# A change to a kernel

A Trainium2 kernel in raw Bass. Each change is traced through the code before it is run; then its result is given, and at the end why.

## The inputs

From the reference program:

~~~python
D_MODEL = 2048
BATCH = 1
SEQ = 256
DEPTH = 1
CHUNK = 64
N_META = 16
ATT_HEADS = 16
ATT_HEAD_DIM = 128
ATT_WIDTH = ATT_HEADS * ATT_HEAD_DIM
CONV_WIDTH = D_MODEL
CONV_GROUPS = 16
CONV_K = 3
Q_BLOCK = 128
EPS = 1e-6
_IN_SIZES = (ATT_WIDTH, ATT_WIDTH, ATT_WIDTH, ATT_HEADS, ATT_WIDTH,
             CONV_WIDTH, CONV_WIDTH, CONV_WIDTH, CONV_WIDTH, D_MODEL, D_MODEL)
N_IN = 4 * ATT_WIDTH + ATT_HEADS + 4 * CONV_WIDTH + 2 * D_MODEL
kernel_name = "fox_shortconv_gated_hybrid_block"
_drawn_inputs = setup_inputs
def setup_inputs(seed: int = 0) -> dict:
    key = jax.random.key(seed)
    ks = jax.random.split(key, 11)
    f32 = jnp.float32
    x = jax.random.normal(ks[0], (BATCH, SEQ, D_MODEL), f32)
    meta_tokens = jax.random.normal(ks[1], (N_META, D_MODEL), f32)
    norm_gain = 1.0 + 0.01 * jax.random.normal(ks[2], (DEPTH, D_MODEL), f32)
    w_in = jax.random.normal(ks[3], (DEPTH, D_MODEL, N_IN), f32) * D_MODEL ** -0.5
    b_f = (jnp.linspace(1.0, 6.0, ATT_HEADS, dtype=f32)[None, :]
           + 0.1 * jax.random.normal(ks[4], (DEPTH, ATT_HEADS), f32))
    conv_w = jax.random.normal(ks[5], (DEPTH, CONV_K, CONV_WIDTH), f32) * CONV_K ** -0.5
    w_att_o = jax.random.normal(ks[6], (DEPTH, ATT_WIDTH, D_MODEL), f32) * ATT_WIDTH ** -0.5
    w_conv_o = jax.random.normal(ks[7], (DEPTH, CONV_WIDTH, D_MODEL), f32) * CONV_WIDTH ** -0.5
    w_out = jax.random.normal(ks[8], (DEPTH, D_MODEL, D_MODEL), f32) * D_MODEL ** -0.5
    final_gain = 1.0 + 0.01 * jax.random.normal(ks[9], (D_MODEL,), f32)
    return {"x": x, "meta_tokens": meta_tokens, "norm_gain": norm_gain, "w_in": w_in,
            "b_f": b_f, "conv_w": conv_w, "w_att_o": w_att_o, "w_conv_o": w_conv_o,
            "w_out": w_out, "final_gain": final_gain}
def setup_inputs(seed=0):
    import zlib
    import numpy as np
    out = dict(_drawn_inputs(seed))
    spreads = {}
    factors = {}
    for name, (base, spread) in spreads.items():
        noise = np.random.default_rng([zlib.crc32(name.encode()), seed]).standard_normal(out[name].shape)
        drawn = base * np.exp(spread * noise) if base else spread * noise
        out[name] = __import__('jax').numpy.asarray(drawn.astype(out[name].dtype))
    for name, factor in factors.items():
        out[name] = (out[name] * factor).astype(out[name].dtype)
    return out
~~~

## The kernel

This version passes the check below. Parts that the changes do not touch are left out, as marked.

~~~python
from contextlib import ExitStack
import concourse.bass as bass
from concourse import mybir
F32 = mybir.dt.float32
F32R = mybir.dt.float32r
ALU = mybir.AluOpType
ACT = mybir.ActivationFunctionType
AX = mybir.AxisListType
P = 128
D = 2048
SEQ = 256
META = 16
TOK = META + SEQ
HEADS = 16
DH = 128
TAPS = 3
EPS = 1e-6
SCALE = DH ** -0.5
NEG = -1e30
KT = D // P
PAIRS = KT // 2
# ... lines 22 to 26 left out
UNIT = 1024
RAW, RING, LEAD = 4, 8, 5
UK = 4
PER = KT // UK
N_CONV, N_F, N_MERGE, N_ATT, N_OUT = 4 * PER, 2, 2 * PER, 4 * PER, 2 * KT
U_CONV = 0
U_F = U_CONV + N_CONV * PAIRS
U_MC = U_F + N_F
U_ATT = U_MC + N_MERGE * PAIRS
U_MA = U_ATT + N_ATT * PAIRS
U_OUT = U_MA + N_MERGE * PAIRS
UNITS = U_OUT + N_OUT
OUT_STEP = 8
OUT_K = OUT_STEP // 2
# ... lines 41 to 46 stand in the diff
FREE_B = FREE_A
FREE_C = {"conv": 1, "f": 1 + PAIRS, "att": 2 + PAIRS, "out": 2 + 3 * PAIRS}
FREE_E = {"conv": 1, "att": 1 + PAIRS, "out": 1 + 3 * PAIRS}
def hybrid_block(nc, x, meta_tokens, norm_gain, w_in, b_f, conv_w, w_att_o, w_conv_o, w_out,
                 final_gain, neg_c_dram, out):
    at, end = {}, {}
    base = (nc.sbuf_base + 31) // 32 * 32
# ... lines 54 to 57 left out
        end[name] = base
# ... lines 59 to 66 left out
    def place(reg, name, shape, dtype=F32):
        t = nc.alloc_sbuf_tensor_at(name, shape, dtype, offset=at[reg])
        size = 4
        for s in shape[1:]:
            size *= s
        at[reg] += (size + 31) // 32 * 32
        assert at[reg] <= end[reg], name
        return t
    misc = lambda name, shape, dtype=F32: place("misc", name, shape, dtype)
    ident = misc("ident", [P, P])
    chan_rows = misc("chan_rows", [(TAPS + 1) * KT, P])
    chan = misc("chan", [P, TAPS + 1, KT])
    bf = misc("bf", [HEADS, 1])
    mask = misc("mask", [P, SC])
# ... lines 81 to 86 stand in the diff
    meta_sumsq = misc("meta_sumsq", [META, 1])
    y_sumsq = misc("y_sumsq", [P, 8])
# ... lines 89 to 95 left out
    rden = misc("rden", [P, 2, 2])
# ... lines 97 to 101 left out
    meta_nat = place("o", "meta_nat", [META, D])
    square = place("m", "square", [P, 2, D])
# ... lines 104 to 113 stand in the diff
    conv = [place("m", f"conv{j}", [P, 2, SEQ]) for j in range(TAPS)]
    conv_gated = place("m", "conv_gated", [P, 2, SEQ])
# ... lines 116 to 126 left out
    bias = place("m", "bias", [P, 2, SC])
    k_hi = place("m", "k_hi", [P, 2, TOK], F32R)
    k_lo = place("m", "k_lo", [P, 2, TOK], F32R)
# ... lines 130 to 142 stand in the diff
    at["h"], at["o"], at["p"] = h_at, o_at, p_at
    x_res = place("h", "x_res", [P, 2, D])
# ... lines 145 to 149 left out
    with ExitStack() as ctx:
        ps = ctx.enter_context(nc.psum_tensor("ps", [P, 8, 512], F32))
        sem = lambda name: ctx.enter_context(nc.semaphore(name))
# ... lines 153 to 160 left out
        w_used = sem("w_used")
        free = {A: sem("free_a"), B: sem("free_b"), C: sem("free_c"), E: sem("free_e")}
        consts = sem("consts")
        ones_made = sem("ones_made")
        ss_act, ss_dve = sem("ss_act"), sem("ss_dve")
        var_done, rstd_done = sem("var_done"), sem("rstd_done")
        normed = [sem(f"normed{t}") for t in range(3)]
        chan_t, chan_done = sem("chan_t"), sem("chan_done")
        h_turned, h_rounded, h_split = sem("h_turned"), sem("h_rounded"), sem("h_split")
        conv_step, conv_sig = sem("conv_step"), sem("conv_sig")
# ... lines 171 to 176 stand in the diff
        att_step, z_exp = sem("att_step"), sem("z_exp")
        merge_step, m_rounded, m_split = sem("merge_step"), sem("m_rounded"), sem("m_split")
        y_ready = sem("y_ready")
        x_res_landed, gain_landed = sem("x_res_landed"), sem("gain_landed")
        y_added, y_ss, y_gained, y_var, y_rstd = (
            sem("y_added"), sem("y_ss"), sem("y_gained"), sem("y_var"), sem("y_rstd"))
# ... lines 183 to 190 stand in the diff
        Y_LAST = (1, 4)
        def h_bank(k):
            return 2 + k % 6
        def count(i, per, c):
            return c if i is None else i * per + c
        @block.sync
        def _(sp):
            def load(i, per, c, src, k=UK):
                sp.wait_ge(w_split, count(i, per, c + 1))
# ... lines 200 to 233 left out
            for t in range(2):
                for side, n, cols in ((0, 2 * t + 1, slice(0, HALF)), (1, t + 1, slice(UNIT, D)),
                                      (0, 2 * t + 2, slice(HALF, UNIT))):
                    sp.wait_ge(y_scaled[side], n)
                    sp.dma_start(out[t * P:(t + 1) * P, cols], y[:, t, cols]).then_inc(stored, 16)
            sp.wait_ge(stored, 6 * 16)
        @block.gpsimd
        def _(pool):
# ... lines 242 to 250 stand in the diff
                                    compare_op=ALU.is_ge, fill=NEG, base=K0, channel_multiplier=1
                                    ).then_inc(consts, 1)
# ... lines 253 to 270 left out
        def _(act):
# ... lines 272 to 278 left out
            for t in range(2):
                for c in range(2):
                    cols = slice(c * D // 2, (c + 1) * D // 2)
                    act.wait_ge(x_landed[t][c], 16)
                    nc.scalar.activation(square[:, t, cols], x_nat[:, t, cols], ACT.Square,
                                         accum_out=sumsq[:, t, c:c + 1]).then_inc(ss_act, 1)
            round_unit(None, 0, 0)
# ... lines 286 to 292 stand in the diff
            for n in range(PER + 1, LEAD + 1):
                round_unit(None, 0, n)
            with act.Fori(0, PAIRS) as i:
                for j in range(1, N_CONV + 1):
                    round_unit(i, N_CONV, U_CONV + j + LEAD)
# ... lines 298 to 307 stand in the diff
            nc.scalar.activation(f_e[:], f_na[:], ACT.Exp).then_inc(f_act, 1)
            act.wait_ge(f_act, 1)
            nc.scalar.activation(f_l[:], f_e[:], ACT.Ln, bias=1.0).then_inc(f_act, 1)
            act.wait_ge(f_dve, 4)
            act.dma_start(neg_c_dram, neg_c[:]).then_inc(c_stored, 16)
            with act.Fori(0, PAIRS) as i:
# ... lines 314 to 322 stand in the diff
                    round_unit(i, N_ATT, U_ATT + j + LEAD)
                    if j == 2:
                        act.wait_ge(bias_made, count(i, 1, 1))
# ... lines 326 to 336 stand in the diff
                        act.wait_ge(att_step, count(i, ATT_STEPS, 2))
                        for b in range(2):
                            for t, keys in enumerate((slice(0, K0), slice(K0, SC))):
                                last = nc.scalar.activation(probs[:, b, keys], probs[:, b, keys], ACT.Exp,
                                                            bias=nmax[:, b, t:t + 1],
                                                            accum_out=den[:, b, t:t + 1])
# ... lines 343 to 368 stand in the diff
                for j in range(RING):
                    round_unit(i, RING, U_OUT + 1 + LEAD + j)
# ... lines 371 to 382 left out
        def _(dve):
            def split_unit(i, per, c):
# ... lines 385 to 390 stand in the diff
            nc.vector.tensor_tensor_reduce(out=square_meta[:], in0=meta_nat[:], in1=meta_nat[:], scale=1.0,
                                           scalar=0.0, op0=ALU.mult, op1=ALU.add,
                                           accum_out=meta_sumsq[:]).then_inc(ss_dve, 1)
            dve.wait_ge(ss_dve, 1)
            nc.vector.tensor_scalar(var[0:META, 2:3], meta_sumsq[:], 1.0 / D, EPS, ALU.mult,
                                    ALU.add).then_inc(var_done, 1)
# ... lines 397 to 415 left out
            dve.wait_ge(chan_done, 1)
            for k in range(KT):
# ... lines 418 to 425 stand in the diff
                dve.sem_inc(free[bank], 1)
            for n in range(KT // UK, LEAD + 1):
                split_unit(None, 0, n)
            with dve.Fori(0, PAIRS) as i:
                def step(n):
                    dve.wait_ge(conv_step, count(i, CONV_STEPS, n))
                for j in range(1, N_CONV + 1):
                    split_unit(i, N_CONV, U_CONV + j + LEAD)
                    if j == 2 * PER:
# ... lines 435 to 439 left out
                        for tap in range(TAPS):
                            if tap > 0:
                                step(tap)
                            for b in range(2):
                                w = chan[:, tap, bass.ds(i * 2 + b, 1)]
                                shifted = cu[:, b, tap:tap + SEQ]
                                if tap == 0:
                                    last = nc.vector.tensor_scalar(conv[0][:, b, :], shifted, w, None, ALU.mult)
                                else:
                                    last = nc.vector.scalar_tensor_tensor(
                                        out=conv[tap][:, b, :], in0=shifted, scalar=w,
                                        in1=conv[tap - 1][:, b, :], op0=ALU.mult, op1=ALU.add)
# ... lines 452 to 469 stand in the diff
            dve.wait_ge(w_used, RING + U_F + N_F)
            dve.wait_ge(bf_landed, 16)
            nc.vector.tensor_scalar(f_x[:], ps[0:HEADS, C, 0:TOK], bf[:], None, ALU.add
                                    ).then_inc(free[C], 1)
            dve.wait_ge(free[C], FREE_C["f"] + 1)
# ... lines 475 to 480 left out
            nc.vector.tensor_tensor(f_nlog[:], f_l[:], f_mn[:], ALU.subtract).then_inc(f_dve, 1)
            dve.wait_ge(f_dve, 3)
            nc.vector.tensor_tensor_scan(out=neg_c[:], data0=f_one[:], data1=f_nlog[:], initial=0.0,
                                         op0=ALU.mult, op1=ALU.add).then_inc(f_dve, 1)
# ... lines 485 to 494 stand in the diff
                for j in range(1, N_ATT + 1):
                    split_unit(i, N_ATT, U_ATT + j + LEAD)
                    if j == PER:
                        dve.wait_ge(kq_rounded, count(i, 2, 1))
# ... lines 499 to 519 stand in the diff
                        nc.vector.tensor_reduce(smax[:, :, 0], probs[:, :, 0:K0], AX.X, ALU.max)
                        nc.vector.tensor_reduce(smax[:, :, 1], probs[:, :, K0:SC], AX.X, ALU.max
                                                ).then_inc(att_step, 1)
                        step(1)
                        nc.vector.tensor_scalar(nmax[:], smax[:], -1.0, None, ALU.mult).then_inc(att_step, 1)
                    if j == 12:
                        dve.wait_ge(exp_done, count(i, 1, 1))
                        nc.vector.reciprocal(rden[:], den[:]).then_inc(att_step, 1)
                        step(3)
                        for b in range(2):
                            for t, keys in enumerate((slice(0, K0), slice(K0, SC))):
                                last = nc.vector.tensor_scalar(probs[:, b, keys], probs[:, b, keys],
                                                               rden[:, b, t:t + 1], None, ALU.mult)
# ... lines 533 to 565 stand in the diff
                nc.vector.tensor_tensor(m_lo[:, bass.ds(i * 2, 2), :], prod2[:],
                                        m_hi[:, bass.ds(i * 2, 2), :].bitcast(F32), ALU.subtract
                                        ).then_inc(m_split, 1)
            rest = UNITS - (U_OUT + 1 + LEAD)
# ... lines 570 to 576 left out
            for n, (t, cols) in enumerate(Y_PIECES):
# ... lines 578 to 594 left out
                last.then_inc(y_var, 1)
                if n in Y_LAST:
                    dve.wait_ge(y_gained, n + 1)
                    dve.wait_ge(y_rstd, t + 1)
                    nc.vector.tensor_scalar(y[:, t, UNIT:D], y_gain[:, t, UNIT:D], rstd[:, t:t + 1], None, ALU.mult
# ... lines 600 to 606 stand in the diff
                cols = part.stop - part.start
                for kk in range(k_in):
                    k = kt0 + kk
                    if before:
# ... lines 611 to 620 stand in the diff
                        after(k)
            def product(dst, a_hi, a_lo, b_hi, b_lo, start=True, stop=True):
# ... lines 623 to 628 stand in the diff
            rows = (TAPS + 1) * KT
            nc.tensor.transpose(ps[:, 0, 0:rows], chan_rows[:], ident[0:rows, 0:rows]).then_inc(chan_t, 1)
            pe.wait_ge(chan_done, 1)
            def turn(k):
# ... lines 633 to 643 left out
                last.then_inc(h_turned, 1)
            def conv_pair(i, first):
                for j in range(first, N_CONV):
                    bank = (A, B, C, E)[j // PER]
                    if j % PER == 0:
# ... lines 649 to 655 stand in the diff
                def before(k):
                    pe.wait_ge(h_split, k + 1)
# ... lines 658 to 687 stand in the diff
                                                  (slice(P, 2 * P), slice(0, TOK), slice(K0, SC))):
                                last = product(ps[:, C + b, dst], q_hi[:, b, qs], q_lo[:, b, qs],
                                               k_hi[:, b, keys], k_lo[:, b, keys])
                        last.then_inc(s_done, 1)
                    if j == 12:
# ... lines 693 to 702 stand in the diff
                        pe.wait_ge(free[C], count(i, 2, FREE_C["att"] + 1))
                        for b in range(2):
# ... lines 705 to 729 stand in the diff
                    bank = (A, B)[j // PER]
                    if j % PER == 0:
# ... lines 732 to 739 stand in the diff
                last = product(ps[:, OUT_BANK[c] + 2 * t + q, :], m_hi[:, k, toks], m_lo[:, k, toks],
                               w_hi[:, slot, w], w_lo[:, slot, w], start=(k == 0), stop=(k == KT - 1))
                if k == KT - 1:
                    last.then_inc(y_ready, 1)
# ... lines 744 to 786 left out
~~~

## The check

Each version is built for the chip and then run in the instruction-level simulator with its race detector on. The run must end, and the outputs must be finite and agree with the reference within bounds. A version can fail by a data race, a semaphore race, a deadlock, NaN or inf, wrong values, a read of memory that it has not written, or a refusal by the build. The simulator fills memory that was never written with NaN and refuses most reads of bytes that still belong to an earlier tile.

## Change 1, to the kernel above

~~~diff
--- before.py
+++ after.py
@@ -41,6 +41,8 @@
 HALF = 512
 K0 = META + P
 SC = K0 + TOK
+TAIL = 2 * META
+HI, LO = 0, 1
 OUT_BANK = (4, 0)
 A, B, C, E = 0, 2, 4, 6
 FREE_A = {"conv": 1, "mc": 1 + PAIRS, "att": 1 + 2 * PAIRS, "ma": 1 + 4 * PAIRS, "out": 1 + 5 * PAIRS}
@@ -81,6 +83,8 @@
     gate = misc("gate", [P, 2, SEQ])
     prod = misc("prod", [P, 2, SEQ])
     prod2 = misc("prod2", [P, 2, SEQ])
+    joined = misc("joined", [P, 2, SEQ])
+    tail_row = misc("tail_row", [2 * META, 2])
     sumsq = misc("sumsq", [P, 2, 2])
     sums = misc("sums", [P, 2])
     warm_up = misc("warm_up", [P, 4])
@@ -104,10 +108,8 @@
     p_at = at["p"]
     square_meta = place("p", "square_meta", [META, D])
     at["o"], at["m"], at["p"] = o_at, m_at, p_at
-    h_hi = place("h", "h_hi", [P, KT, TOK], F32R)
-    h_lo = place("h", "h_lo", [P, KT, TOK], F32R)
-    o_hi = place("o", "o_hi", [P, KT, SEQ], F32R)
-    o_lo = place("o", "o_lo", [P, KT, SEQ], F32R)
+    h = place("h", "h", [P, 2, KT, TOK], F32R)
+    o = place("o", "o", [P, 2, KT, SEQ], F32R)
     partial = place("p", "partial", [P, KT, SEQ])
     u_sb = place("m", "u_sb", [P, 2, CONV_TOK])
     cu = place("m", "cu", [P, 2, CONV_TOK])
@@ -130,13 +132,13 @@
     q_hi = place("m", "q_hi", [P, 2, SEQ], F32R)
     q_lo = place("m", "q_lo", [P, 2, SEQ], F32R)
     v_t = place("m", "v_t", [P, 2, TOK])
-    v_hi = place("m", "v_hi", [P, 2, 3 * P], F32R)
-    v_lo = place("m", "v_lo", [P, 2, 3 * P], F32R)
-    probs = place("m", "probs", [P, 2, SC])
-    p_hi = place("m", "p_hi", [P, 2, 3 * P], F32R)
-    p_lo = place("m", "p_lo", [P, 2, 3 * P], F32R)
-    tail_hi = place("m", "tail_hi", [META, 2, 2 * META], F32R)
-    tail_lo = place("m", "tail_lo", [META, 2, 2 * META], F32R)
+    v_hi = place("m", "v_hi", [P, 2, 2 * P], F32R)
+    v_lo = place("m", "v_lo", [P, 2, 2 * P], F32R)
+    probs_flat = place("m", "probs", [P, SC + K0 - META + 2 * TOK])
+    probs = probs_flat[:, 0:2 * SC].rearrange("q (b k) -> q b k", k=SC)
+    probs_t = place("m", "probs_t", [P, 2, 2, 3 * P], F32R)
+    v_tail = place("m", "v_tail", [3 * TAIL, 2, P], F32R)
+    p_tail = place("m", "p_tail", [3 * TAIL, 2, 2, META], F32R)
     at["m"] = m_at
     m_hi = place("m", "m_hi", [P, KT, SEQ], F32R)
     m_lo = place("m", "m_lo", [P, KT, SEQ], F32R)
@@ -171,6 +173,7 @@
         o_rounded, o_split = sem("o_rounded"), sem("o_split")
         f_dve, f_act, c_stored = sem("f_dve"), sem("f_act"), sem("c_stored")
         bias_landed, bias_made = sem("bias_landed"), sem("bias_made")
+        q_split, gate_ready, mc_step = sem("q_split"), sem("gate_ready"), sem("mc_step")
         kq_rounded, v_rounded, p_rounded = sem("kq_rounded"), sem("v_rounded"), sem("p_rounded")
         s_done, exp_done, v_turned, p_turned, pv_done = (
             sem("s_done"), sem("exp_done"), sem("v_turned"), sem("p_turned"), sem("pv_done"))
@@ -183,8 +186,9 @@
         y_scaled = [sem("y_scaled_left"), sem("y_scaled_right")]
         stored = sem("stored")
         block = ctx.enter_context(nc.Block())
-        CONV_STEPS = 4
-        ATT_STEPS = 6
+        CONV_STEPS = 6
+        ATT_STEPS = 8
+        MERGE_STEPS = 2
         Y_PIECES = [(0, slice(0, UNIT)), (0, slice(UNIT, D)),
                     (1, slice(0, UNIT)), (1, slice(UNIT, UNIT + HALF)), (1, slice(UNIT + HALF, D))]
         Y_READY = (2, 4, 6, 7, 8)
@@ -242,9 +246,14 @@
             nc.gpsimd.memset(ident[:], 1.0).then_inc(ones_made, 1)
             nc.gpsimd.memset(mask[:], 0.0).then_inc(ones_made, 1)
             nc.gpsimd.memset(minus_half[:], -0.5).then_inc(ones_made, 1)
-            pool.wait_ge(ones_made, 3)
+            nc.gpsimd.memset(tail_row[:], 1.0).then_inc(ones_made, 1)
+            pool.wait_ge(ones_made, 4)
             nc.gpsimd.affine_select(out=ident[:], in_=ident[:], pattern=[[-1, P]], compare_op=ALU.is_equal,
                                     fill=0.0, base=0, channel_multiplier=1).then_inc(consts, 1)
+            nc.gpsimd.affine_select(out=tail_row[:, 0:1], in_=tail_row[:, 0:1], pattern=[[1, 1]],
+                                    compare_op=ALU.is_ge, fill=0.0, base=META - 1, channel_multiplier=-1)
+            nc.gpsimd.affine_select(out=tail_row[:, 1:2], in_=tail_row[:, 1:2], pattern=[[1, 1]],
+                                    compare_op=ALU.is_ge, fill=0.0, base=-META, channel_multiplier=1)
             nc.gpsimd.affine_select(out=mask[:, 0:K0], in_=mask[:, 0:K0], pattern=[[-1, K0]],
                                     compare_op=ALU.is_ge, fill=NEG, base=META, channel_multiplier=1)
             nc.gpsimd.affine_select(out=mask[:, K0:SC], in_=mask[:, K0:SC], pattern=[[-1, TOK]],
@@ -286,7 +295,7 @@
             act.wait_ge(chan_done, 1)
             for k in range(KT):
                 act.wait_ge(h_turned, k + 1)
-                nc.scalar.activation(h_hi[:, k, :], ps[:, h_bank(k), 0:TOK], ACT.Copy,
+                nc.scalar.activation(h[:, HI, k, :], ps[:, h_bank(k), 0:TOK], ACT.Copy,
                                      scale=chan[:, TAPS, k:k + 1]).then_inc(h_rounded, 1)
                 if k % UK == UK - 1:
                     round_unit(None, 0, k // UK + 1)
@@ -298,10 +307,10 @@
                     if j == PER:
                         act.wait_ge(w_used, count(i, N_CONV, RING + U_CONV + j))
                         nc.scalar.copy(u_sb[:], ps[:, A:A + 2, 0:CONV_TOK]).then_inc(free[A], 1)
-                act.wait_ge(w_used, count(i, N_CONV, RING + U_CONV + N_CONV))
-                nc.scalar.activation(gate[:], ps[:, E:E + 2, 0:SEQ], ACT.Sigmoid).then_inc(conv_sig, 1)
-                act.wait_ge(conv_step, count(i, CONV_STEPS, 4))
-                nc.scalar.copy(o_hi[:, bass.ds(i * 2, 2), :], prod2[:]).then_inc(o_rounded, 1)
+                act.wait_ge(free[E], count(i, 1, FREE_E["conv"] + 1))
+                nc.scalar.activation(gate[:], joined[:], ACT.Sigmoid).then_inc(conv_sig, 1)
+                act.wait_ge(conv_step, count(i, CONV_STEPS, 6))
+                nc.scalar.copy(o[:, HI, bass.ds(i * 2, 2), :], prod2[:]).then_inc(o_rounded, 1)
             for j in range(1, N_F + 1):
                 round_unit(None, 0, U_F + j + LEAD)
             act.wait_ge(f_dve, 1)
@@ -314,9 +323,8 @@
                 for j in range(1, N_MERGE + 1):
                     round_unit(i, N_MERGE, U_MC + j + LEAD)
                     if j == PER:
-                        act.wait_ge(w_used, count(i, N_MERGE, RING + U_MC + j))
-                        act.wait_ge(free[B], count(i, 1, FREE_B["mc"]))
-                        nc.scalar.activation(gate[:], ps[:, A:A + 2, 0:SEQ], ACT.Sigmoid).then_inc(free[A], 1)
+                        act.wait_ge(free[A], count(i, 1, FREE_A["mc"] + 1))
+                        nc.scalar.activation(gate[:], joined[:], ACT.Sigmoid).then_inc(gate_ready, 1)
             act.wait_ge(c_stored, 16)
             with act.Fori(0, PAIRS) as i:
                 for j in range(1, N_ATT + 1):
@@ -326,11 +334,14 @@
                         act.dma_start(neg_cb[:], neg_c_dram[bass.ds(i * 2, 2), :].partition_broadcast(P)
                                       ).then_inc(bias_landed, 16)
                     if j in (PER, 2 * PER, 3 * PER):
-                        act.wait_ge(w_used, count(i, N_ATT, RING + U_ATT + j))
+                        if j == 2 * PER:
+                            act.wait_ge(free[B], count(i, 2, FREE_B["att"] + 1))
+                        else:
+                            act.wait_ge(w_used, count(i, N_ATT, RING + U_ATT + j))
                         if j == PER:
                             nc.scalar.copy(k_hi[:], ps[:, A:A + 2, 0:TOK]).then_inc(kq_rounded, 1)
                         elif j == 2 * PER:
-                            nc.scalar.copy(q_hi[:], ps[:, B:B + 2, 0:SEQ]).then_inc(kq_rounded, 1)
+                            nc.scalar.copy(q_hi[:], joined[:]).then_inc(kq_rounded, 1)
                         else:
                             nc.scalar.copy(v_t[:], ps[:, A:A + 2, 0:TOK]).then_inc(free[A], 1)
                     if j == 11:
@@ -343,26 +354,30 @@
                         last.then_inc(exp_done, 1)
                     if j == 14:
                         act.wait_ge(v_turned, count(i, 1, 1))
-                        nc.scalar.copy(v_hi[:, :, 0:2 * P], ps[:, E:E + 2, 0:2 * P])
-                        nc.scalar.copy(v_hi[0:META, :, 2 * P:3 * P], ps[0:META, E:E + 2, 2 * P:3 * P]
-                                       ).then_inc(v_rounded, 1)
+                        nc.scalar.copy(v_hi[:], ps[:, E:E + 2, 0:2 * P])
+                        for rows in (slice(0, TAIL), slice(TAIL, 2 * TAIL)):
+                            last = nc.scalar.copy(v_tail[rows, :, :], ps[0:TAIL, E:E + 2, 2 * P:3 * P])
+                        last.then_inc(v_rounded, 1)
                     if j == 15:
                         act.wait_ge(p_turned, count(i, 1, 1))
-                        nc.scalar.copy(p_hi[:], ps[:, C:C + 2, 0:3 * P])
-                        nc.scalar.copy(tail_hi[:], ps[0:META, C:C + 2, 3 * P:3 * P + 2 * META]
-                                       ).then_inc(p_rounded, 1)
-                act.wait_ge(w_used, count(i, N_ATT, RING + U_ATT + N_ATT))
-                nc.scalar.activation(gate[:], ps[:, B:B + 2, 0:SEQ], ACT.Exp, scale=-1.0).then_inc(z_exp, 1)
-                act.wait_ge(free[E], count(i, 2, FREE_E["att"] + 2))
-                nc.scalar.copy(o_hi[:, bass.ds(i * 2, 2), :], prod2[:]).then_inc(o_rounded, 1)
+                        nc.scalar.copy(probs_t[:, HI, :, :], ps[:, C:C + 2, 0:3 * P])
+                        for rows in (slice(0, TAIL), slice(2 * TAIL, 3 * TAIL)):
+                            for t in range(2):
+                                last = nc.scalar.activation(p_tail[rows, :, t, :],
+                                                            ps[0:TAIL, C:C + 2, 3 * P:3 * P + META],
+                                                            ACT.Copy, scale=tail_row[:, t:t + 1])
+                        last.then_inc(p_rounded, 1)
+                act.wait_ge(free[B], count(i, 2, FREE_B["att"] + 2))
+                nc.scalar.activation(gate[:], joined[:], ACT.Exp, scale=-1.0).then_inc(z_exp, 1)
+                act.wait_ge(att_step, count(i, ATT_STEPS, ATT_STEPS))
+                nc.scalar.copy(o[:, HI, bass.ds(i * 2, 2), :], prod2[:]).then_inc(o_rounded, 1)
             with act.Fori(0, PAIRS) as i:
                 for j in range(1, N_MERGE + 1):
                     round_unit(i, N_MERGE, U_MA + j + LEAD)
                     if j == PER:
-                        act.wait_ge(w_used, count(i, N_MERGE, RING + U_MA + j))
-                        act.wait_ge(free[B], count(i, 1, FREE_B["ma"]))
-                        nc.scalar.activation(gate[:], ps[:, A:A + 2, 0:SEQ], ACT.Sigmoid).then_inc(free[A], 1)
-                act.wait_ge(merge_step, count(i, 1, 1))
+                        act.wait_ge(free[A], count(i, 1, FREE_A["ma"] + 1))
+                        nc.scalar.activation(gate[:], joined[:], ACT.Sigmoid).then_inc(gate_ready, 1)
+                act.wait_ge(merge_step, count(i, MERGE_STEPS, 2))
                 nc.scalar.copy(m_hi[:, bass.ds(i * 2, 2), :], prod2[:]).then_inc(m_rounded, 1)
             rest = UNITS - (U_OUT + 1 + LEAD)
             with act.Fori(0, rest // RING) as i:
@@ -385,6 +400,9 @@
                 dve.wait_ge(w_rounded, count(i, per, c + 1))
                 nc.vector.tensor_tensor(w_lo[:, c % RING, :], w_raw[:, c % RAW, :],
                                         w_hi[:, c % RING, :].bitcast(F32), ALU.subtract).then_inc(w_split, 1)
+            def join(bank, dst):
+                nc.vector.tensor_reduce(dst[:], ps[:, bank:bank + 2, :].rearrange("p b (s n) -> p b n s", n=SEQ),
+                                        AX.X, ALU.add).then_inc(free[bank], 1)
             dve.sem_inc(w_split, RAW)
             dve.sem_inc(w_used, RING)
             dve.wait_ge(meta_landed, 16)
@@ -418,8 +436,8 @@
                 if k % 4 == 0:
                     split_unit(None, 0, k // 4)
                 dve.wait_ge(h_rounded, k + 1)
-                nc.vector.scalar_tensor_tensor(out=h_lo[:, k, :], in0=ps[:, h_bank(k), 0:TOK],
-                                               scalar=chan[:, TAPS, k:k + 1], in1=h_hi[:, k, :].bitcast(F32),
+                nc.vector.scalar_tensor_tensor(out=h[:, LO, k, :], in0=ps[:, h_bank(k), 0:TOK],
+                                               scalar=chan[:, TAPS, k:k + 1], in1=h[:, HI, k, :].bitcast(F32),
                                                op0=ALU.mult, op1=ALU.subtract).then_inc(h_split, 1)
             dve.wait_ge(h_split, KT)
             for bank in (A, B, C, E):
@@ -452,18 +470,22 @@
                             last.then_inc(conv_step, 1)
                     if j == 3 * PER:
                         dve.wait_ge(w_used, count(i, N_CONV, RING + U_CONV + j))
+                        join(C, joined)
+                        dve.wait_ge(free[C], count(i, 1, FREE_C["conv"] + 1))
                         step(3)
-                        nc.vector.tensor_tensor(conv_gated[:], ps[:, C:C + 2, 0:SEQ], conv[TAPS - 1][:], ALU.mult
-                                                ).then_inc(free[C], 1)
+                        nc.vector.tensor_tensor(conv_gated[:], joined[:], conv[TAPS - 1][:], ALU.mult
+                                                ).then_inc(conv_step, 1)
+                dve.wait_ge(w_used, count(i, N_CONV, RING + U_CONV + N_CONV))
+                step(4)
+                join(E, joined)
+                dve.wait_ge(free[E], count(i, 1, FREE_E["conv"] + 1))
                 dve.wait_ge(conv_sig, count(i, 1, 1))
-                nc.vector.tensor_tensor(prod[:], ps[:, E:E + 2, 0:SEQ], gate[:], ALU.mult
-                                        ).then_inc(free[E], 1)
-                dve.wait_ge(free[C], count(i, 1, FREE_C["conv"] + 1))
-                dve.wait_ge(free[E], count(i, 1, FREE_E["conv"] + 1))
+                nc.vector.tensor_tensor(prod[:], joined[:], gate[:], ALU.mult).then_inc(conv_step, 1)
+                step(5)
                 nc.vector.tensor_tensor(prod2[:], prod[:], conv_gated[:], ALU.mult).then_inc(conv_step, 1)
                 dve.wait_ge(o_rounded, count(i, 1, 1))
-                nc.vector.tensor_tensor(o_lo[:, bass.ds(i * 2, 2), :], prod2[:],
-                                        o_hi[:, bass.ds(i * 2, 2), :].bitcast(F32), ALU.subtract
+                nc.vector.tensor_tensor(o[:, LO, bass.ds(i * 2, 2), :], prod2[:],
+                                        o[:, HI, bass.ds(i * 2, 2), :].bitcast(F32), ALU.subtract
                                         ).then_inc(o_split, 1)
             for j in range(1, N_F + 1):
                 split_unit(None, 0, U_F + j + LEAD)
@@ -485,10 +507,15 @@
             with dve.Fori(0, PAIRS) as i:
                 for j in range(1, N_MERGE + 1):
                     split_unit(i, N_MERGE, U_MC + j + LEAD)
+                    if j == PER:
+                        dve.wait_ge(w_used, count(i, N_MERGE, RING + U_MC + j))
+                        join(A, joined)
                 dve.wait_ge(w_used, count(i, N_MERGE, RING + U_MC + N_MERGE))
-                dve.wait_ge(free[A], count(i, 1, FREE_A["mc"] + 1))
-                nc.vector.tensor_tensor(partial[:, bass.ds(i * 2, 2), :], ps[:, B:B + 2, 0:SEQ], gate[:], ALU.mult
-                                        ).then_inc(free[B], 1)
+                dve.wait_ge(gate_ready, count(i, 1, 1))
+                join(B, joined)
+                dve.wait_ge(free[B], count(i, 1, FREE_B["mc"] + 1))
+                nc.vector.tensor_tensor(partial[:, bass.ds(i * 2, 2), :], joined[:], gate[:], ALU.mult
+                                        ).then_inc(mc_step, 1)
             with dve.Fori(0, PAIRS) as i:
                 def step(n):
                     dve.wait_ge(att_step, count(i, ATT_STEPS, n))
@@ -499,21 +526,22 @@
                         nc.vector.tensor_tensor(k_lo[:], ps[:, A:A + 2, 0:TOK], k_hi[:].bitcast(F32), ALU.subtract
                                                 ).then_inc(free[A], 1)
                     if j == 2 * PER:
+                        dve.wait_ge(w_used, count(i, N_ATT, RING + U_ATT + j))
+                        join(B, joined)
+                        dve.wait_ge(free[B], count(i, 2, FREE_B["att"] + 1))
                         dve.wait_ge(kq_rounded, count(i, 2, 2))
-                        nc.vector.tensor_tensor(q_lo[:], ps[:, B:B + 2, 0:SEQ], q_hi[:].bitcast(F32), ALU.subtract
-                                                ).then_inc(free[B], 1)
+                        nc.vector.tensor_tensor(q_lo[:], joined[:], q_hi[:].bitcast(F32), ALU.subtract
+                                                ).then_inc(q_split, 1)
                     if j == 14:
                         dve.wait_ge(v_rounded, count(i, 1, 1))
-                        nc.vector.tensor_tensor(v_lo[:, :, 0:2 * P], ps[:, E:E + 2, 0:2 * P],
-                                                v_hi[:, :, 0:2 * P].bitcast(F32), ALU.subtract)
-                        rest = slice(2 * P, 3 * P)
-                        nc.vector.tensor_tensor(v_lo[0:META, :, rest], ps[0:META, E:E + 2, rest],
-                                                v_hi[0:META, :, rest].bitcast(F32), ALU.subtract
+                        nc.vector.tensor_tensor(v_lo[:], ps[:, E:E + 2, 0:2 * P], v_hi[:].bitcast(F32), ALU.subtract)
+                        nc.vector.tensor_tensor(v_tail[2 * TAIL:3 * TAIL, :, :], ps[0:TAIL, E:E + 2, 2 * P:3 * P],
+                                                v_tail[0:TAIL, :, :].bitcast(F32), ALU.subtract
                                                 ).then_inc(free[E], 1)
                     if j == 10:
                         dve.wait_ge(s_done, count(i, 1, 1))
                         dve.wait_ge(bias_made, count(i, 1, 2))
-                        nc.vector.scalar_tensor_tensor(out=probs[:], in0=ps[:, C:C + 2, 0:SC], scalar=SCALE,
+                        nc.vector.scalar_tensor_tensor(out=probs, in0=ps[:, C:C + 2, 0:SC], scalar=SCALE,
                                                        in1=bias[:], op0=ALU.mult, op1=ALU.add
                                                        ).then_inc(free[C], 1)
                         dve.wait_ge(free[C], count(i, 2, FREE_C["att"] + 1))
@@ -533,33 +561,45 @@
                         last.then_inc(att_step, 1)
                     if j == 15:
                         dve.wait_ge(p_rounded, count(i, 1, 1))
-                        nc.vector.tensor_tensor(p_lo[:], ps[:, C:C + 2, 0:3 * P], p_hi[:].bitcast(F32),
-                                                ALU.subtract)
-                        nc.vector.tensor_tensor(tail_lo[:], ps[0:META, C:C + 2, 3 * P:3 * P + 2 * META],
-                                                tail_hi[:].bitcast(F32), ALU.subtract).then_inc(free[C], 1)
+                        nc.vector.tensor_tensor(probs_t[:, LO, :, :], ps[:, C:C + 2, 0:3 * P],
+                                                probs_t[:, HI, :, :].bitcast(F32), ALU.subtract)
+                        for t in range(2):
+                            last = nc.vector.scalar_tensor_tensor(
+                                out=p_tail[TAIL:2 * TAIL, :, t, :], in0=ps[0:TAIL, C:C + 2, 3 * P:3 * P + META],
+                                scalar=tail_row[:, t:t + 1], in1=p_tail[0:TAIL, :, t, :].bitcast(F32),
+                                op0=ALU.mult, op1=ALU.subtract)
+                        last.then_inc(free[C], 1)
+                dve.wait_ge(w_used, count(i, N_ATT, RING + U_ATT + N_ATT))
+                join(B, joined)
                 dve.wait_ge(z_exp, count(i, 1, 1))
                 nc.vector.tensor_scalar(prod[:], gate[:], 1.0, None, ALU.add).then_inc(att_step, 1)
                 step(5)
                 nc.vector.reciprocal(prod2[:], prod[:]).then_inc(att_step, 1)
                 step(6)
-                nc.vector.tensor_tensor(prod[:], ps[:, B:B + 2, 0:SEQ], prod2[:], ALU.mult
-                                        ).then_inc(free[B], 1)
                 dve.wait_ge(free[B], count(i, 2, FREE_B["att"] + 2))
+                nc.vector.tensor_tensor(prod[:], joined[:], prod2[:], ALU.mult).then_inc(att_step, 1)
                 dve.wait_ge(pv_done, count(i, 1, 1))
-                nc.vector.tensor_tensor(prod2[:], ps[:, E:E + 2, 0:SEQ], prod[:], ALU.mult
-                                        ).then_inc(free[E], 1)
+                step(7)
+                join(E, joined)
+                dve.wait_ge(free[E], count(i, 2, FREE_E["att"] + 2))
+                nc.vector.tensor_tensor(prod2[:], joined[:], prod[:], ALU.mult).then_inc(att_step, 1)
                 dve.wait_ge(o_rounded, count(i, 1, PAIRS + 1))
-                nc.vector.tensor_tensor(o_lo[:, bass.ds(i * 2, 2), :], prod2[:],
-                                        o_hi[:, bass.ds(i * 2, 2), :].bitcast(F32), ALU.subtract
+                nc.vector.tensor_tensor(o[:, LO, bass.ds(i * 2, 2), :], prod2[:],
+                                        o[:, HI, bass.ds(i * 2, 2), :].bitcast(F32), ALU.subtract
                                         ).then_inc(o_split, 1)
+            dve.wait_ge(mc_step, PAIRS)
             with dve.Fori(0, PAIRS) as i:
                 for j in range(1, N_MERGE + 1):
                     split_unit(i, N_MERGE, U_MA + j + LEAD)
+                    if j == PER:
+                        dve.wait_ge(w_used, count(i, N_MERGE, RING + U_MA + j))
+                        join(A, joined)
                 dve.wait_ge(w_used, count(i, N_MERGE, RING + U_MA + N_MERGE))
-                dve.wait_ge(free[A], count(i, 1, FREE_A["ma"] + 1))
-                nc.vector.tensor_tensor(prod[:], ps[:, B:B + 2, 0:SEQ], gate[:], ALU.mult
-                                        ).then_inc(free[B], 1)
+                dve.wait_ge(gate_ready, count(i, 1, PAIRS + 1))
+                join(B, joined)
                 dve.wait_ge(free[B], count(i, 1, FREE_B["ma"] + 1))
+                nc.vector.tensor_tensor(prod[:], joined[:], gate[:], ALU.mult).then_inc(merge_step, 1)
+                dve.wait_ge(merge_step, count(i, MERGE_STEPS, 1))
                 nc.vector.tensor_tensor(prod2[:], prod[:], partial[:, bass.ds(i * 2, 2), :], ALU.add
                                         ).then_inc(merge_step, 1)
                 dve.wait_ge(m_rounded, count(i, 1, 1))
@@ -600,7 +640,7 @@
                                             ).then_inc(y_scaled[1], 1)
         @block.tensor
         def _(pe):
-            def project(i, per, c, bank, rhs_hi, rhs_lo, part, kt0, blocks=2, k_in=UK,
+            def project(i, per, c, bank, src, part, kt0, blocks=2, k_in=UK,
                         before=None, after=None):
                 pe.wait_ge(w_split, count(i, per, RAW + c + 1))
                 width = UNIT // k_in
@@ -611,10 +651,13 @@
                         before(k)
                     for b in range(blocks):
                         w = slice(kk * width + b * P, kk * width + (b + 1) * P)
-                        dst = ps[:, bank + b, 0:cols]
                         hi, lo = w_hi[:, c % RING, w], w_lo[:, c % RING, w]
-                        last = product(dst, hi, lo, rhs_hi[:, k, part], rhs_lo[:, k, part],
-                                       start=(k == 0), stop=(k == KT - 1))
+                        if cols == SEQ:
+                            last = wide_product(halves(bank + b), hi, lo, src[:, :, k, part],
+                                                start=(k == 0), stop=(k == KT - 1))
+                        else:
+                            last = product(ps[:, bank + b, 0:cols], hi, lo, src[:, HI, k, part],
+                                           src[:, LO, k, part], start=(k == 0), stop=(k == KT - 1))
                         if kk == k_in - 1 and b == blocks - 1:
                             last.then_inc(w_used, 1)
                     if after:
@@ -623,6 +666,13 @@
                 nc.tensor.matmul(dst, a_hi, b_hi, start=start, stop=False)
                 nc.tensor.matmul(dst, a_hi, b_lo, start=False, stop=False)
                 return nc.tensor.matmul(dst, a_lo, b_hi, start=False, stop=stop)
+            def halves(bank):
+                return ps[:, bank, :].rearrange("p (s n) -> p s n", n=SEQ)
+            def tails(ap):
+                return ap.rearrange("p (t n) -> p t n", n=P)[:, :, P - META:P]
+            def wide_product(dst, a_hi, a_lo, b, start=True, stop=True):
+                nc.tensor.matmul(dst, a_hi, b, start=start, stop=False)
+                return nc.tensor.matmul(dst[:, HI, :], a_lo, b[:, HI, :], start=False, stop=stop)
             ALL, REAL, CONV = slice(0, TOK), slice(META, TOK), slice(META - TAPS + 1, TOK)
             pe.wait_ge(consts, 1)
             pe.wait_ge(rows_landed, 32)
@@ -649,7 +699,7 @@
                         name = {A: FREE_A, B: FREE_B, C: FREE_C, E: FREE_E}[bank]
                         pe.wait_ge(free[bank], count(i, 1, name["conv"]))
                     part = CONV if j < 2 * PER else REAL
-                    project(i, N_CONV, U_CONV + j, bank, h_hi, h_lo, part, j % PER * UK)
+                    project(i, N_CONV, U_CONV + j, bank, h, part, j % PER * UK)
             for k in range(6):
                 turn(k)
             for j in range(PER):
@@ -658,30 +708,30 @@
                 def after(k):
                     if k + 6 < KT:
                         turn(k + 6)
-                project(None, 0, U_CONV + j, A, h_hi, h_lo, CONV, j * UK, before=before, after=after)
+                project(None, 0, U_CONV + j, A, h, CONV, j * UK, before=before, after=after)
             conv_pair(None, PER)
             with pe.Fori(1, PAIRS) as i:
                 conv_pair(i, 0)
             pe.wait_ge(free[C], FREE_C["f"])
             for j in range(N_F):
-                project(None, 0, U_F + j, C, h_hi, h_lo, ALL, j * 8, blocks=1, k_in=8)
+                project(None, 0, U_F + j, C, h, ALL, j * 8, blocks=1, k_in=8)
             pe.wait_ge(o_split, PAIRS)
             with pe.Fori(0, PAIRS) as i:
                 for j in range(N_MERGE):
                     bank = (A, B)[j // PER]
                     if j % PER == 0:
                         pe.wait_ge(free[bank], count(i, 1, FREE_A["mc"]))
-                    src_hi, src_lo, part = (h_hi, h_lo, REAL) if j < PER else (o_hi, o_lo, slice(0, SEQ))
-                    project(i, N_MERGE, U_MC + j, bank, src_hi, src_lo, part, j % PER * UK)
+                    src, part = (h, REAL) if j < PER else (o, slice(0, SEQ))
+                    project(i, N_MERGE, U_MC + j, bank, src, part, j % PER * UK)
             with pe.Fori(0, PAIRS) as i:
                 for j in range(N_ATT):
                     bank = (A, B)[j // PER % 2]
                     if j % PER == 0:
                         pe.wait_ge(free[bank], count(i, 2, FREE_A["att"] + j // (2 * PER)))
                     part = REAL if j // PER in (1, 3) else ALL
-                    project(i, N_ATT, U_ATT + j, bank, h_hi, h_lo, part, j % PER * UK)
+                    project(i, N_ATT, U_ATT + j, bank, h, part, j % PER * UK)
                     if j == 9:
-                        pe.wait_ge(free[B], count(i, 2, FREE_B["att"] + 1))
+                        pe.wait_ge(q_split, count(i, 1, 1))
                         pe.wait_ge(free[C], count(i, 2, FREE_C["att"]))
                         for b in range(2):
                             for qs, keys, dst in ((slice(0, P), slice(0, K0), slice(0, K0)),
@@ -693,10 +743,11 @@
                         pe.wait_ge(free[A], count(i, 2, FREE_A["att"] + 2))
                         pe.wait_ge(free[E], count(i, 2, FREE_E["att"]))
                         for b in range(2):
-                            for t in range(3):
-                                toks = slice(t * P, min((t + 1) * P, TOK))
-                                last = nc.tensor.transpose(ps[0:toks.stop - toks.start, E + b, t * P:(t + 1) * P],
-                                                           v_t[:, b, toks], ident[:])
+                            for t in range(2):
+                                toks = slice(t * P, (t + 1) * P)
+                                nc.tensor.transpose(ps[:, E + b, toks], v_t[:, b, toks], ident[:])
+                            last = nc.tensor.transpose(ps[0:TAIL, E + b, 2 * P:3 * P],
+                                                       tails(v_t[:, b, META:TOK]), ident[:])
                         last.then_inc(v_turned, 1)
                     if j == 13:
                         pe.wait_ge(att_step, count(i, ATT_STEPS, 4))
@@ -705,25 +756,21 @@
                             nc.tensor.transpose(ps[:, C + b, 0:P], probs[:, b, 0:P], ident[:])
                             nc.tensor.transpose(ps[:, C + b, P:2 * P], probs[:, b, K0:K0 + P], ident[:])
                             nc.tensor.transpose(ps[:, C + b, 2 * P:3 * P], probs[:, b, K0 + P:K0 + 2 * P], ident[:])
-                            for t, keys in enumerate((slice(P, K0), slice(SC - META, SC))):
-                                tail = slice(3 * P + t * META, 3 * P + (t + 1) * META)
-                                last = nc.tensor.matmul(ps[0:META, C + b, tail], probs[:, b, keys],
-                                                        ident[:, P - META:P], start=True, stop=True)
+                            start = b * SC + K0 - META
+                            both = probs_flat[:, start:start + 2 * TOK].rearrange(
+                                "q (t k) -> q t k", k=TOK)[:, :, 0:META]
+                            last = nc.tensor.matmul(ps[0:TAIL, C + b, 3 * P:3 * P + META], both,
+                                                    ident[:, P - META:P], start=True, stop=True)
                         last.then_inc(p_turned, 1)
                 pe.wait_ge(free[C], count(i, 2, FREE_C["att"] + 2))
                 pe.wait_ge(free[E], count(i, 2, FREE_E["att"] + 1))
                 for b in range(2):
-                    o = ps[:, E + b, 0:SEQ]
-                    product(o, v_hi[:, b, 0:P], v_lo[:, b, 0:P], p_hi[:, b, 0:2 * P], p_lo[:, b, 0:2 * P],
-                            stop=False)
-                    first, second = slice(0, META), slice(META, 2 * META)
-                    product(o[:, P - META:P], v_hi[0:META, b, P:2 * P], v_lo[0:META, b, P:2 * P],
-                            tail_hi[:, b, first], tail_lo[:, b, first], start=False, stop=False)
-                    product(o[:, P:2 * P], v_hi[:, b, P:2 * P], v_lo[:, b, P:2 * P],
-                            p_hi[:, b, 2 * P:3 * P], p_lo[:, b, 2 * P:3 * P], start=False, stop=False)
-                    last = product(o[:, 2 * P - META:2 * P], v_hi[0:META, b, 2 * P:3 * P],
-                                   v_lo[0:META, b, 2 * P:3 * P], tail_hi[:, b, second], tail_lo[:, b, second],
-                                   start=False)
+                    o_t = halves(E + b)
+                    wide_product(o_t, v_hi[:, b, 0:P], v_lo[:, b, 0:P], probs_t[:, :, b, 0:2 * P], stop=False)
+                    wide_product(o_t[:, :, P:2 * P], v_hi[:, b, P:2 * P], v_lo[:, b, P:2 * P],
+                                 probs_t[:, :, b, 2 * P:3 * P], start=False, stop=False)
+                    last = nc.tensor.matmul(tails(o_t[:, HI, :]), v_tail[:, b, :], p_tail[:, b, :, :],
+                                            start=False, stop=True)
                 last.then_inc(pv_done, 1)
             with pe.Fori(0, PAIRS) as i:
                 for j in range(N_MERGE):
@@ -732,8 +779,8 @@
                         pe.wait_ge(free[bank], count(i, 1, FREE_A["ma"]))
                     if j == PER:
                         pe.wait_ge(o_split, 2 * PAIRS)
-                    src_hi, src_lo, part = (h_hi, h_lo, REAL) if j < PER else (o_hi, o_lo, slice(0, SEQ))
-                    project(i, N_MERGE, U_MA + j, bank, src_hi, src_lo, part, j % PER * UK)
+                    src, part = (h, REAL) if j < PER else (o, slice(0, SEQ))
+                    project(i, N_MERGE, U_MA + j, bank, src, part, j % PER * UK)
             def out_product(u, t, q):
                 k, c = u // OUT_STEP * OUT_K + u % OUT_K, u // OUT_K % 2
                 toks, w, slot = slice(t * P, (t + 1) * P), slice(q * HALF, (q + 1) * HALF), (U_OUT + u) % RING
~~~

### Trace

**1. Diff inventory.**
- Constants: TAIL = 32, HI/LO = 0/1.
- `misc` gains joined [P,2,256] (2048 B) and tail_row [32,2].
- h_hi/h_lo become `h`[P,2,KT,TOK]; o_hi/o_lo become `o`.
- v_hi/v_lo shrink. probs becomes a view of probs_flat. p_hi/p_lo become probs_t. The tail tensors become v_tail and p_tail [96,...].
- Semaphores q_split, gate_ready, mc_step are new. CONV_STEPS is 6, ATT_STEPS 8, MERGE_STEPS 2.
- Pool: one more memset, two selects on tail_row.
- ScalarE reads joined instead of PSUM for the gates and q, and copies the tails.
- VectorE: `join` sums two halves of banks A, B, C, E.
- TensorE: `wide_product` writes 512 columns; the PV tails become one K = 96 matmul.

**2. Wide product.** For REAL, cols is 256 = SEQ. `halves(bank+b)` is [128,2,256], 512 fp32, exactly one 2 KiB bank. `src[:, :, k, part]` is also [128,2,256]. The HI half receives a_hi·b_hi and a_lo·b_hi, and the LO half a_hi·b_lo: the same three terms as before. The start flag at k = 0 clears the bank's bits (the Trainium skill, PSUM page) and its matmul writes all 512 columns, so later matmuls add in both halves. CONV (258) and ALL (272) keep `product`, reading `src[:, HI, k, part]`. Conv banks C and E (j ≥ 8), merge A and B, and attention q and z (j//PER 1 and 3) are wide, and each is read only through join. Bank A in attention is narrow and its readers are unchanged.

**3. join.** The input is [P,2,256,2] after the rearrange, three free dims, reduced over s. The output joined[:] is [P,2,256] fp32. There is one PSUM input, which VectorE may read. Both halves of each bank were written.

**4. Conv counts.** Three taps give 1, 2, 3, conv_gated 4, prod 5, prod2 6, so the total is 6. For i = 0: join(C) raises free[C] from 1 to 2, and the wait is FREE_C["conv"]+1 = 2. step(4) precedes join(E), so the read of joined has ended. ScalarE waits free[E] ≥ 2, then reads joined. In the next trip join(C) comes after `conv_sig` ≥ 1, so ScalarE's read has ended. step(5) covers prod, and step(4) covers conv_gated. For i = 7 the waits are 9 on free and 48 on conv_step, both met.

**5. Merge mc.** free[A] stands at 9 after conv; join A makes 10, and ScalarE waits 9+0+1. VectorE waits gate_ready 1 before join(B) overwrites joined. Can ScalarE overwrite gate while VectorE still multiplies partial in pair i−1? The old wait on free[B] is gone. ScalarE now waits for join A of pair i, which VectorE issues after that multiply. The Trainium skill calls VectorE's queue strict FIFO, and the kernel already uses one increment on a `last` instruction for several before it. Join A's completion therefore follows the multiply's reads. Join A also overwrites joined after the multiply, a same-engine write after read. mc_step reaches 8 and is waited for before ma reads partial.

**6. Attention counts.** att_step runs 1, 2 (j=10), 3, 4 (j=12), 5 add, 6 reciprocal, 7 product, 8 prod2. TensorE's wait for 4 at j=13 scales by 8. free[B] starts at 17: join at j=8 gives 18, the last join 19, and the waits are +1 and +2. Middle trip i=3: 17+6+1 = 24, met by three pairs' six plus one. q_split is one per pair; TensorE waits i+1, and it follows kq_rounded 2 and k_lo. free[E] starts at 9: the v_tail instruction gives 10, join(E) 11, and VectorE waits 9+2. z_exp precedes join(E), so ScalarE no longer reads joined. step(7) covers prod before prod2 is written.

**7. Deadlock.** At j=8 ScalarE has already rounded unit 8+5 before it waits for free[B]. VectorE splits that unit, waits w_used for eight units, then joins. TensorE needs only units already split. At the pair's end, w_used for unit 16 is incremented before TensorE's PV waits, so join(B) proceeds. In mc and ma ScalarE rounds unit j+5 before waiting on free[A]. No cycle.

**8. Probability tails.** K0=144, SC=416. For b=0 start is 128: t=0 gives keys 128..143, t=1 gives 400..415. For b=1 start is 544 and the slice ends at 1088, the width of probs_flat (416+128+544). The elements actually read end at 832, inside written probs. The stationary operand has 32 columns, so output rows 0..31 by 16 queries: `ps[0:TAIL, C+b, 384:400]`. This matches ScalarE's and VectorE's reads.

**9. Value tails.** `tails(v_t[:, b, META:TOK])` takes tokens 128..143 and 256..271, in row order t·16+k, as the probabilities do. v_tail rows are hi, hi, lo; p_tail rows are hi (ScalarE), lo (VectorE), hi (ScalarE). The product is hi·hi + hi·lo + lo·hi. All 96 rows are written before free[C]+2 and free[E]+1, on which TensorE waits. The destination columns 112..127 and 240..255 of the HI half match p_tail's t order.

**10. Mask tail_row.** Column 0 keeps 15−p ≥ 0, rows 0..15; column 1 keeps p−16 ≥ 0, rows 16..31. Each query tile gets only its own tail, and finite other rows become zero. The selects carry no increment. Is a reader ordered? They follow `ones_made` 4 and precede the mask select that increments consts. ScalarE reads tail_row only after p_turned, which follows att_step 4, which follows bias_made 2. The bias producer is in left-out lines; if it is Pool work using mask, it comes after these selects on every core. This remains the one open ordering link.

**11. Operand rules.** VectorE's p_tail instruction has SBUF inputs p_tail[0:32] and tail_row, both in quadrant 0, so the different-quadrant hazard does not arise. v_tail's has one SBUF input. Outputs start at 32 or 64. ScalarE already used Copy with a pointer scale. Stationary operands with two free dims are new, in a transpose and a matmul; the Trainium skill describes later dims as element steps and sets no two-dim limit there.

**12. Reuse.** v_tail and p_tail of pair i+1 are rewritten after v_turned and p_turned, which TensorE signals after pair i's PV. q_hi is rewritten after free[B], which follows w_used of later matmuls.

**13. ma and space.** merge_step is 1 then 2; gate_ready waits 9+i; free[A] waits 34+i; all are met. Region m changes by −2048+1024−512+1280 = −256 B. `misc` grows 2080 B, and its limit is in left-out lines, so the total cannot be formed.

**14. Weighing.** No fault was found. The riskiest new access is the shared joined buffer, closed by conv_sig, gate_ready, kq_rounded and z_exp before each overwrite. Remaining doubt lies in the `misc` space, the multi-dim stationary operands, and the unseen bias producer. The forecast is a pass.

Verdict before the run: it passes the check (chance of passing: 84 in 100).

### Result

The version was refused by the build.

~~~text
AssertionError: matmul: the stationary operand (lhsT) lowers to [[544, 128], [128, 2], [1, 16]], which must be a [K, M] pattern with exactly one free dimension (got 3 dims including the partition dim); slice or rearrange lhsT so its free dims merge (the compiler back end: "RHS AP can only have one free dimension")
  line 831, in kernel: hybrid_block(nc, *args, neg_c_dram, out)
  line 641, in hybrid_block: @block.tensor
  line 749, in _: last = nc.tensor.transpose(ps[0:TAIL, E + b, 2 * P:3 * P],
~~~

## Trying a fix

The build refuses a stationary operand with two free dimensions. `[[544, 128], [128, 2], [1, 16]]` is `tails(v_t[:, b, META:TOK])`: row 2 * 272 = 544, then two runs of 16 tokens, 128 apart. They cannot merge. Change 1 introduced it, and step 11 only doubted it. The same slip follows at j == 13: `both` has two runs of 16 keys, TOK = 272 apart. A repair needs 32 stationary columns in one run. For values, ScalarE can pack both runs from PSUM beside `v_t`. For probabilities no copy is needed: columns 128..159 hold tail 0 in rows 0..15, columns 384..415 hold tail 1 in rows 16..31, and `tail_row` already zeroes the other rows. Each needs its own 16 output columns.

~~~diff
--- before.py
+++ after.py
@@ -135,9 +135,10 @@
     v_hi = place("m", "v_hi", [P, 2, 2 * P], F32R)
     v_lo = place("m", "v_lo", [P, 2, 2 * P], F32R)
-    probs_flat = place("m", "probs", [P, SC + K0 - META + 2 * TOK])
+    probs_flat = place("m", "probs", [P, 2 * SC])
     probs = probs_flat[:, 0:2 * SC].rearrange("q (b k) -> q b k", k=SC)
     probs_t = place("m", "probs_t", [P, 2, 2, 3 * P], F32R)
     v_tail = place("m", "v_tail", [3 * TAIL, 2, P], F32R)
     p_tail = place("m", "p_tail", [3 * TAIL, 2, 2, META], F32R)
+    v_ends = place("m", "v_ends", [P, 2, TAIL])
     at["m"] = m_at
     m_hi = place("m", "m_hi", [P, KT, SEQ], F32R)
@@ -344,4 +345,7 @@
                             nc.scalar.copy(q_hi[:], joined[:]).then_inc(kq_rounded, 1)
                         else:
+                            for t in range(2):
+                                nc.scalar.copy(v_ends[:, :, t * META:(t + 1) * META],
+                                               ps[:, A:A + 2, (t + 1) * P:(t + 1) * P + META])
                             nc.scalar.copy(v_t[:], ps[:, A:A + 2, 0:TOK]).then_inc(free[A], 1)
                     if j == 11:
@@ -365,5 +369,6 @@
                             for t in range(2):
                                 last = nc.scalar.activation(p_tail[rows, :, t, :],
-                                                            ps[0:TAIL, C:C + 2, 3 * P:3 * P + META],
+                                                            ps[0:TAIL, C:C + 2, 3 * P + t * META:
+                                                               3 * P + (t + 1) * META],
                                                             ACT.Copy, scale=tail_row[:, t:t + 1])
                         last.then_inc(p_rounded, 1)
@@ -566,5 +571,6 @@
                         for t in range(2):
                             last = nc.vector.scalar_tensor_tensor(
-                                out=p_tail[TAIL:2 * TAIL, :, t, :], in0=ps[0:TAIL, C:C + 2, 3 * P:3 * P + META],
+                                out=p_tail[TAIL:2 * TAIL, :, t, :],
+                                in0=ps[0:TAIL, C:C + 2, 3 * P + t * META:3 * P + (t + 1) * META],
                                 scalar=tail_row[:, t:t + 1], in1=p_tail[0:TAIL, :, t, :].bitcast(F32),
                                 op0=ALU.mult, op1=ALU.subtract)
@@ -748,5 +754,5 @@
                                 nc.tensor.transpose(ps[:, E + b, toks], v_t[:, b, toks], ident[:])
                             last = nc.tensor.transpose(ps[0:TAIL, E + b, 2 * P:3 * P],
-                                                       tails(v_t[:, b, META:TOK]), ident[:])
+                                                       v_ends[:, b, :], ident[:])
                         last.then_inc(v_turned, 1)
                     if j == 13:
@@ -757,9 +763,8 @@
                             nc.tensor.transpose(ps[:, C + b, P:2 * P], probs[:, b, K0:K0 + P], ident[:])
                             nc.tensor.transpose(ps[:, C + b, 2 * P:3 * P], probs[:, b, K0 + P:K0 + 2 * P], ident[:])
-                            start = b * SC + K0 - META
-                            both = probs_flat[:, start:start + 2 * TOK].rearrange(
-                                "q (t k) -> q t k", k=TOK)[:, :, 0:META]
-                            last = nc.tensor.matmul(ps[0:TAIL, C + b, 3 * P:3 * P + META], both,
-                                                    ident[:, P - META:P], start=True, stop=True)
+                            for t, keys in enumerate((slice(P, P + TAIL), slice(SC - TAIL, SC))):
+                                tail = slice(3 * P + t * META, 3 * P + (t + 1) * META)
+                                last = nc.tensor.matmul(ps[0:TAIL, C + b, tail], probs[:, b, keys],
+                                                        ident[:, P - META:P], start=True, stop=True)
                         last.then_inc(p_turned, 1)
                 pe.wait_ge(free[C], count(i, 2, FREE_C["att"] + 2))
~~~

Both stationary operands become one run of 32 columns. `v_ends` takes 256 B and `probs_flat` gives back 1024 B, so region m stays below its earlier total. No count changes: the copies precede the `free[A]` increment, and their next overwrite follows `v_turned`. Columns 384..415 of bank C are all written, and masked rows are finite. The remaining risk is a second build limit or a race in the widened paths that never got built. Chance of passing: 77 in 100.

The patched version failed with a data race.

~~~text
RaceCondition: Single-core race (core 0)
WRITE(joined_57) without proper synchronization with prior op READ(joined_57) which is DVE instruction #290, but this WRITE is only synchronized with DVE instructions through #289.
Prior Instruction I-1573 : DVE TensorTensor out=[dt.float32@partial_81_set:R[DVE_tmp_1580][[4096, 128], [1, 512]]] in=[dt.float32@joined_57_set:[[512, 128], [1, 512]], dt.float32@gate_54_set:[[512, 128], [1, 512]]] op=AluOpType.mult  update:S[mc_step]++1
Current Instruction I-1548 : DVE TensorReduce wait:S[w_used]>=R[DVE_tmp_1545] out=[dt.float32@joined_57_set:[[512, 128], [1, 512]]] in=[dt.float32@ps_set:[[4096, 128], [512, 2], [1, 256], [256, 2]]] op=AluOpType.add axis=AxisListType.X  update:S[free_a]++1
~~~

### A second try, on top of the first

The first fault is gone: the version builds and reaches the mc loop, where a race of change 1 that the refusal hid now shows. I-1573, DVE #290, multiplies `joined` by `gate` into `partial` and increments `mc_step`. I-1548 is the next trip's `join(A, joined)`, synchronized only through #289. Its `w_used` wait covers units up to U_MC + 3 of that pair, split at j = 6 of the previous trip, before the multiply. Step 5 took queue order as enough for this write after read, and the check does not. Nothing waits on `mc_step` until after attention. The conv, attention and ma trips already wait for the multiply or for a later VectorE instruction. A repair needs one wait on `mc_step` after the multiply, which covers the next trip and the first attention join.

~~~diff
--- before.py
+++ after.py
@@ -522,4 +522,5 @@
                 nc.vector.tensor_tensor(partial[:, bass.ds(i * 2, 2), :], joined[:], gate[:], ALU.mult
                                         ).then_inc(mc_step, 1)
+                dve.wait_ge(mc_step, count(i, 1, 1))
             with dve.Fori(0, PAIRS) as i:
                 def step(n):
~~~

Trip i has issued i + 1 multiplies, so the wait for i + 1 on `mc_step` is met by VectorE itself and cannot deadlock. Each later `join(A, joined)` is then ordered after the read, and so is ScalarE's rewrite of `gate` through `free[A]`. No total changes; the later wait for PAIRS still holds. The attention joins, recounted, have waits before each overwrite. What remains is an attention fault not yet reached, in the tails or the widened value product. Chance of passing: 80 in 100.

The patched version passed the check.

The run confirms one-run stationary operands and an ordered mc reuse of `joined`; it was not run on a chip. The patch cures the faults for the check. It gives up the single matmul for both probability tails and adds two ScalarE copies per pair. VectorE now waits before the next trip's splits; waiting for `i` just before `join(A, joined)` would mend it too. The first attention join was already ordered by `w_used`.

## Why change 1 failed

The rule behind the refusal comes from the message: a stationary operand is a [K, M] pattern with exactly one free dimension. The kernel before the change passed one-range slices, whose columns form one run.

The second fault has its own rule: the check wants a VectorE write ordered by a wait or an explicit drain after an earlier VectorE read of the same bytes, and queue order does not count. A wait that reaches the reader or a later VectorE compute instruction supplies that order. Before the change the mc trips had no such reuse: the multiply took its operand from `ps[:, B:B + 2, 0:SEQ]`, and `joined` did not exist.

On a chip. The build refuses this version, so no program exists and nothing reaches a chip.

The trace in hindsight. Step 11 missed the fault that the build met first. It noticed the place, "Stationary operands with two free dims are new, in a transpose and a matmul", and let it stand on "no two-dim limit there"; step 14 kept it only as a doubt. A general account of element steps was taken as permission for this operand. The printed code gave a sign: every earlier stationary operand shown, such as `hi`, `lo`, `v_t[:, b, toks]` and `probs[:, b, keys]`, was a single run of columns, and the change added the first two that could not merge. Steps 8 and 9 computed the right elements for both but never compared the outer steps with the inner count.

Step 5 met the second fault too. It asked about the multiply of pair i−1, then let strict FIFO and the kernel's use of `last` stand for a semaphore. One increment on `last` covers earlier instructions only for whoever waits on it, directly or through another engine that waited, and nothing waited on it before the next join A. Step 14 rightly called `joined` the riskiest access, but `conv_sig`, `gate_ready`, `kq_rounded` and `z_exp` close only ScalarE's reads of it. VectorE's own reads needed the same list, and the mc multiply had no entry.

The space sum of −256 B, the 2080 B for `misc`, and the attention counts recount correctly.

To carry over. When a change feeds TensorE a strided or rearranged slice as the stationary operand of a matmul or transpose, write out its [step, count] pairs and check that the free dims merge into one. If they do not, the builder refuses it (outside `perf_mode=DoubleRow`), even where every element address is right. When a change routes several stages through one shared buffer, list every reader before each overwrite, those on the writing engine included, and name the wait that orders each.
